# A change to a kernel

A Trainium2 kernel in Tile. Each change is traced through the code before it is run; then its result is given, and at the end why.

## The inputs

From the reference program:

~~~python
D_MODEL = 2048
BATCH = 1
SEQ = 256
DEPTH = 2
N_HEADS = 16
HEAD_DIM = D_MODEL // N_HEADS
D_FF = 4 * D_MODEL
N_META = 16
BLOCK = 128
N_A_LAYERS = DEPTH // 2
N_B_LAYERS = DEPTH - N_A_LAYERS
RMS_EPS = 1e-6
FGATE_BIAS_LO = 1.0
FGATE_BIAS_HI = 6.0
kernel_name = "yoco_fox_stickbreak_hybrid"
_drawn_inputs = setup_inputs
def setup_inputs(seed: int = 0) -> dict:
    key = jax.random.key(seed)
    ks = jax.random.split(key, 16)
    f32 = jnp.float32
    d_in_scale = D_MODEL ** -0.5
    x = jax.random.normal(ks[0], (BATCH, SEQ, D_MODEL), f32)
    meta_tokens = jax.random.normal(ks[1], (N_META, D_MODEL), f32)
    norm_attn = 1.0 + 0.02 * jax.random.normal(ks[2], (DEPTH, D_MODEL), f32)
    norm_mlp = 1.0 + 0.02 * jax.random.normal(ks[3], (DEPTH, D_MODEL), f32)
    w_up = jax.random.normal(ks[4], (DEPTH, D_MODEL, D_FF), f32) * d_in_scale
    w_down = jax.random.normal(ks[5], (DEPTH, D_FF, D_MODEL), f32) * (D_FF ** -0.5)
    fox_w_in = jax.random.normal(ks[6], (N_A_LAYERS, D_MODEL, 3 * D_MODEL + N_HEADS), f32) * d_in_scale
    fox_b_f = (jnp.linspace(FGATE_BIAS_LO, FGATE_BIAS_HI, N_HEADS, dtype=f32)[None, :]
               + 0.1 * jax.random.normal(ks[7], (N_A_LAYERS, N_HEADS), f32))
    fox_w_o = jax.random.normal(ks[8], (N_A_LAYERS, D_MODEL, D_MODEL), f32) * d_in_scale
    kv_norm = 1.0 + 0.02 * jax.random.normal(ks[9], (D_MODEL,), f32)
    w_kv = jax.random.normal(ks[10], (D_MODEL, 2 * D_MODEL), f32) * d_in_scale
    sb_w_q = jax.random.normal(ks[11], (N_B_LAYERS, D_MODEL, D_MODEL), f32) * d_in_scale
    sb_w_o = jax.random.normal(ks[12], (N_B_LAYERS, D_MODEL, D_MODEL), f32) * d_in_scale
    final_norm = 1.0 + 0.02 * jax.random.normal(ks[13], (D_MODEL,), f32)
    return {"x": x, "meta_tokens": meta_tokens, "norm_attn": norm_attn, "norm_mlp": norm_mlp,
            "w_up": w_up, "w_down": w_down, "fox_w_in": fox_w_in, "fox_b_f": fox_b_f,
            "fox_w_o": fox_w_o, "kv_norm": kv_norm, "w_kv": w_kv, "sb_w_q": sb_w_q,
            "sb_w_o": sb_w_o, "final_norm": final_norm}
def setup_inputs(seed=0):
    import zlib
    import numpy as np
    out = dict(_drawn_inputs(seed))
    spreads = {}
    factors = {'norm_attn': 4.969, 'kv_norm': 6.2, 'final_norm': 7.708, 'norm_mlp': 3.262}
    for name, (base, spread) in spreads.items():
        noise = np.random.default_rng([zlib.crc32(name.encode()), seed]).standard_normal(out[name].shape)
        drawn = base * np.exp(spread * noise) if base else spread * noise
        out[name] = __import__('jax').numpy.asarray(drawn.astype(out[name].dtype))
    for name, factor in factors.items():
        out[name] = (out[name] * factor).astype(out[name].dtype)
    return out
~~~

## The kernel

This version passes the check below.

~~~python
import math
from contextlib import ExitStack
import concourse.bass as bass
import concourse.tile as tile
from concourse import mybir
from concourse._compat import with_exitstack
from concourse.masks import make_identity
F32 = mybir.dt.float32
F32R = mybir.dt.float32r
AF = mybir.ActivationFunctionType
ALU = mybir.AluOpType
AX = mybir.AxisListType
P = 128
D = 2048
NC = D // P
M = 16
S = 256
T = M + S
EPS = 1e-6
BIG = 1.0e30
QSCALE = 1.0 / math.sqrt(P)
N_FF = 4
ROWS = {0: (48, 368), M: (0, 320)}
XROW = 640
G_A0, G_M0, G_KV, G_A1, G_M1, G_FIN = range(6)
@with_exitstack
def yoco_kernel(ctx: ExitStack, tc: tile.TileContext, hT_in, gains, b_f, w_f, w_qkv0, w_o0, w_up, w_dn,
                w_kv, w_q1, w_o1, outT):
    nc = tc.nc
    const = ctx.enter_context(tc.tile_pool(name="const", bufs=1))
    wraw = ctx.enter_context(tc.tile_pool(name="wraw", bufs=4))
    align = ctx.enter_context(tc.tile_pool(name="align", bufs=1))
    wspl = ctx.enter_context(tc.tile_pool(name="wspl", bufs=4))
    xs = ctx.enter_context(tc.tile_pool(name="xs", bufs=2))
    tmp = ctx.enter_context(tc.tile_pool(name="tmp", bufs=2))
    att = ctx.enter_context(tc.tile_pool(name="att", bufs=2))
    pacc = ctx.enter_context(tc.tile_pool(name="pacc", bufs=4, space=bass.MemoryType.PSUM))
    patt = ctx.enter_context(tc.tile_pool(name="patt", bufs=4, space=bass.MemoryType.PSUM))
    nc.scalar.preload_act_table_set("natural_log_exp_and_others")
    hT = const.tile([P, NC, T], F32, name="hT")
    g_sb = const.tile([P, 6, NC], F32, name="g_sb")
    bf_sb = const.tile([NC, 1], F32, name="bf_sb")
    mean_w = const.tile([P, P], F32, name="mean_w")
    nc.vector.memset(mean_w, 1.0 / D)
    idle = patt.tile([P, 512], F32, tag="patt", name="idle")
    for _ in range(9):
        nc.tensor.matmul(idle[:, :P], mean_w, mean_w, start=True, stop=True)
    ident = const.tile([P, P], F32, name="ident")
    make_identity(nc, ident)
    nones = const.tile([P, P], F32, name="nones")
    nc.vector.memset(nones, -1.0)
    nones_r = const.tile([P, P], F32R, name="nones_r")
    nc.vector.tensor_copy(nones_r, nones)
    ntri = const.tile([P, P], F32, name="ntri")
    nc.gpsimd.memset(ntri, -1.0)
    nc.gpsimd.affine_select(out=ntri, in_=ntri, compare_op=ALU.is_ge, fill=0.0, base=0,
                            pattern=[[-1, P]], channel_multiplier=1)
    ntri_r = const.tile([P, P], F32R, name="ntri_r")
    nc.vector.tensor_copy(ntri_r, ntri)
    maskA = const.tile([P, 416], F32, name="maskA")
    nc.gpsimd.memset(maskA, 0.0)
    nc.gpsimd.affine_select(out=maskA[:, 0:144], in_=maskA[:, 0:144], compare_op=ALU.is_ge, fill=BIG,
                            base=M, pattern=[[-1, 144]], channel_multiplier=1)
    nc.gpsimd.affine_select(out=maskA[:, 144:416], in_=maskA[:, 144:416], compare_op=ALU.is_ge, fill=BIG,
                            base=M + P, pattern=[[-1, T]], channel_multiplier=1)
    maskM = const.tile([P, 4, 32], F32, name="maskM")
    nc.gpsimd.memset(maskM, 0.0)
    nc.gpsimd.affine_select(out=maskM, in_=maskM, compare_op=ALU.is_ge, fill=BIG, base=0,
                            pattern=[[-32, 4], [-1, 32]], channel_multiplier=1)
    nc.gpsimd.affine_select(out=maskM, in_=maskM, compare_op=ALU.is_ge, fill=BIG, base=31,
                            pattern=[[32, 4], [0, 32]], channel_multiplier=-1)
    maskB = const.tile([P, 400], F32, name="maskB")
    nc.gpsimd.memset(maskB, 0.0)
    nc.gpsimd.affine_select(out=maskB[:, 0:256], in_=maskB[:, 0:256], compare_op=ALU.is_gt, fill=-BIG,
                            base=M, pattern=[[1, 256]], channel_multiplier=-1)
    nc.gpsimd.affine_select(out=maskB[:, 256:400], in_=maskB[:, 256:400], compare_op=ALU.is_gt, fill=-BIG,
                            base=0, pattern=[[1, 144]], channel_multiplier=-1)
    maskC = const.tile([P, 4, M], F32, name="maskC")
    nc.gpsimd.memset(maskC, 0.0)
    nc.gpsimd.affine_select(out=maskC, in_=maskC, compare_op=ALU.is_gt, fill=-BIG, base=M,
                            pattern=[[32, 4], [1, M]], channel_multiplier=-1)
    nc.gpsimd.affine_select(out=maskC, in_=maskC, compare_op=ALU.is_ge, fill=-BIG, base=-M,
                            pattern=[[-32, 4], [0, M]], channel_multiplier=1)
    maskD = const.tile([P, 8, M], F32, name="maskD")
    nc.gpsimd.memset(maskD, 1.0)
    nc.gpsimd.affine_select(out=maskD, in_=maskD, compare_op=ALU.is_ge, fill=0.0, base=0,
                            pattern=[[-M, 8], [0, M]], channel_multiplier=1)
    nc.gpsimd.affine_select(out=maskD, in_=maskD, compare_op=ALU.is_ge, fill=0.0, base=M - 1,
                            pattern=[[M, 8], [0, M]], channel_multiplier=-1)
    pad = align.tile([P, 32], F32, name="pad")
    nc.gpsimd.memset(pad, 0.0)
    eps_sb = pad[:, 31:32]
    nc.gpsimd.memset(eps_sb, EPS)
    class Split:
        def __init__(self, label, t0):
            n = T - t0
            self.t0 = t0
            rows = xs.tile([P, NC * XROW + 64], F32R, tag="x", name=f"x_{label}")
            hi, lo = ROWS[t0]
            rows = rows[:, hi:hi + NC * XROW].rearrange("p (c t) -> p c t", c=NC)
            d = lo - hi
            self.hi, self.lo = rows[:, :, :n], rows[:, :, d:d + n]
            if t0:
                self.wide = rows[:, :, :n + 6]
                nc.gpsimd.tensor_copy(rows[:, :, n:n + 6], pad[:, :6].unsqueeze(1).to_broadcast([P, NC, 6]))
    def split_chunk(sp, gi, c):
        g = g_sb[:, gi, c:c + 1]
        nc.scalar.activation(sp.hi[:, c], hT[:, c, sp.t0:], AF.Copy, scale=g)
        nc.vector.scalar_tensor_tensor(out=sp.lo[:, c], in0=hT[:, c, sp.t0:], scalar=g,
                                       in1=sp.hi[:, c].bitcast(F32), op0=ALU.mult, op1=ALU.subtract)
    class Norm:
        def __init__(self, label, t0):
            self.label, self.t0 = label, t0
            self.acc = tmp.tile([P, T], F32, tag="ssq", bufs=1, name=f"ssq_{label}")
        def add(self, c):
            t0 = self.t0
            if c == 0:
                nc.scalar.activation(self.acc[:, t0:], hT[:, c, t0:], AF.Square)
                return
            sq = tmp.tile([P, T], F32, tag="sq", name=f"sq_{self.label}_{c}")
            nc.scalar.activation(sq[:, t0:], hT[:, c, t0:], AF.Square)
            nc.vector.tensor_tensor(out=self.acc[:, t0:], in0=self.acc[:, t0:], in1=sq[:, t0:], op=ALU.add)
        def finish(self):
            n = T - self.t0
            ps = patt.tile([P, 512], F32, tag="patt", name=f"pms_{self.label}")
            nc.tensor.matmul(ps[:, :n], mean_w, self.acc[:, self.t0:], start=True, stop=True)
            a = tmp.tile([P, T], F32, tag="sq", name=f"rs_a_{self.label}")
            y = tmp.tile([P, T], F32, tag="rs_y", bufs=1, name=f"rs_y_{self.label}")
            t = tmp.tile([P, T], F32, tag="sq", name=f"rs_t_{self.label}")
            r = tmp.tile([P, T], F32, tag="rstd", name=f"rstd_{self.label}")
            nc.vector.tensor_scalar(a[:, :n], ps[:, :n], EPS, None, op0=ALU.add)
            nc.scalar.activation(y[:, :n], a[:, :n], AF.Ln)
            nc.scalar.activation(y[:, :n], y[:, :n], AF.Exp, scale=-0.5)
            nc.vector.tensor_tensor(out=t[:, :n], in0=y[:, :n], in1=y[:, :n], op=ALU.mult)
            nc.vector.tensor_tensor(out=t[:, :n], in0=t[:, :n], in1=a[:, :n], op=ALU.mult)
            nc.vector.tensor_scalar(t[:, :n], t[:, :n], -0.5, 1.5, op0=ALU.mult, op1=ALU.add)
            nc.vector.tensor_tensor(out=r[:, self.t0:], in0=y[:, :n], in1=t[:, :n], op=ALU.mult)
            return r
    uid = [0]
    queued, pinned = [], [False]
    def gemm_matmul(*args, **kw):
        ins = nc.tensor.matmul(*args, **kw).ins
        if queued and pinned[0]:
            tc.add_manual_dep(ins, queued[0].name, mybir.DependencyInfo(mybir.DependencyClass.NoSync,
                                                                        mybir.DependencyReason.DATA))
        queued[:] = [ins]
    def gemm_group(wblk, sp, t0, evac, before={}, after={}, load_x=None):
        uid[0] += 1
        u = uid[0]
        accs = [pacc.tile([P, 512], F32, tag="acc", name=f"acc_{u}_{m}") for m in range(4)]
        n = T - t0
        for kb in range(4):
            src_w = wblk[kb].rearrange("p (k c) -> p k c", k=4)
            if kb in before:
                before[kb]()
            piece = 1 if load_x is not None and kb < 2 else 2
            raws = [wraw.tile([P, 2, 512], F32, tag="raw", name=f"raw_{u}_{kb}_{hf}") for hf in range(2)]
            for k0 in range(0, 4, piece):
                if load_x is not None:
                    load_x(range(4 * kb + k0, 4 * kb + k0 + piece))
                if load_x is not None and kb == k0 == 0:
                    for c0 in (0, 256):
                        nc.scalar.dma_start(raws[0][:, 0, c0:c0 + 256], src_w[:, 0, c0:c0 + 256])
                else:
                    nc.sync.dma_start(raws[k0 // 2][:, k0 % 2:k0 % 2 + piece], src_w[:, k0:k0 + piece])
            parts = []
            for hf in range(2):
                whi, wlo = (wspl.tile([P, 2, 576], F32R, tag=f"w{x}", name=f"w{x}_{u}_{kb}_{hf}") for x in ("hi", "lo"))
                o = 16 if t0 else 0
                whi, wlo = whi[:, :, o:o + 512], wlo[:, :, o:o + 512]
                boxes = [(o, piece, 0, 512) for o in range(0, 2, piece)]
                if load_x is not None and kb == hf == 0:
                    boxes[:1] = [(0, 1, 0, 256), (0, 1, 256, 512)]
                for o, no, c0, c1 in boxes:
                    src = raws[hf][:, o:o + no, c0:c1]
                    hp, lp = whi[:, o:o + no, c0:c1], wlo[:, o:o + no, c0:c1]
                    on_act = nc.scalar.activation(hp, src, AF.Copy)
                    on_dve = nc.vector.tensor_tensor(out=lp, in0=src, in1=hp.bitcast(F32), op=ALU.subtract)
                parts.append((whi, wlo))
            if kb in after:
                with tc.issue_after(on_act.ins), tc.issue_after(on_dve.ins):
                    after[kb]()
            if load_x is not None and kb == 0:
                runs = [([kc], range(4)) for kc in range(4)]
            elif kb in (0, 3):
                runs = [(range(4), [m]) for m in range(4)]
            else:
                runs = [(range(2 * hf, 2 * hf + 2), range(4)) for hf in range(2)]
            pinned[0] = load_x is None
            for kcs, ms in runs:
                pairs = ((0, sp.hi), (0, sp.lo), (1, sp.hi))
                if t0:
                    products = [(kc, m, *pair) for pair in pairs for kc in kcs for m in ms]
                else:
                    products = [(kc, m, *pair) for m in ms for kc in kcs for pair in pairs]
                left = {m: 3 * len(kcs) for m in ms}
                wide = [(0, 0, 0), (1, 0, 1), (2, 1, 1)] if t0 and u % 4 == 1 else []
                for kc, m, part, x in products:
                    first, left[m] = kb == kc == 0 and left[m] == 3 * len(kcs), left[m] - 1
                    nw = n
                    if m == 3 and x is sp.hi and (kb, kc, part) in wide:
                        x, nw = sp.wide, n + 6
                    gemm_matmul(accs[m][:, :nw], parts[kc // 2][part][:, kc % 2, m * P:(m + 1) * P], x[:, 4 * kb + kc],
                                start=first, stop=kb == kc == 3 and left[m] == 0)
                if kb == 3:
                    for m in ms:
                        evac(m, accs[m][:, :n])
    def residual_add(c, acc, t0, t1=T):
        nc.vector.tensor_tensor(out=hT[:, c, t0:t1], in0=acc, in1=hT[:, c, t0:t1], op=ALU.add)
    norm = Norm("a0", 0)
    xa = Split("a0", 0)
    box = {}
    def load_x(chunks):
        c0, n = chunks[0], len(chunks)
        nc.sync.dma_start(hT[:, c0:c0 + n, :], hT_in[:, c0:c0 + n, :])
        if c0 == 0:
            nc.sync.dma_start(g_sb, gains)
        for c in chunks:
            split_chunk(xa, G_A0, c)
    def first_norm(kb):
        if kb == 1:
            box["wf"] = load_gates()
        for c in range(4 * kb, 4 * kb + 4):
            norm.add(c)
    fq_sb = const.tile([P, 2, NC], F32, name="fq_sb")
    fqm_sb = const.tile([P, 4], F32, name="fqm_sb")
    f_dram = tc.dram_tile([NC, T], F32, name="f_dram")
    def load_gates():
        nc.scalar.dma_start(bf_sb, b_f)
        wf_sb = att.tile([P, NC, NC], F32, tag="v_sb", name="wf_sb")
        wf = att.tile([P, NC, 2 * NC], F32R, tag="v_sb", name="wf")
        nc.scalar.dma_start(wf_sb, w_f)
        nc.scalar.activation(wf[:, :, :NC], wf_sb, AF.Copy)
        nc.vector.tensor_tensor(out=wf[:, :, NC:], in0=wf_sb, in1=wf[:, :, :NC].bitcast(F32), op=ALU.subtract)
        both = att.tile([P, P], F32, tag="pk", name="both")[:2 * NC, :NC]
        nc.vector.tensor_tensor(out=both, in0=ident[:2 * NC, :NC], in1=ident[:2 * NC, NC:2 * NC], op=ALU.add)
        return wf, both
    def gate_products():
        wf, _ = box["wf"]
        pf = box["pf"] = patt.tile([P, 512], F32, tag="patt", name="pf")
        for k in range(NC):
            nc.tensor.matmul(pf[:2 * NC, :T], wf[:, k, :], xa.hi[:, k], start=k == 0, stop=False)
            nc.tensor.matmul(pf[:2 * NC, :T], wf[:, k, :], xa.lo[:, k], start=False, stop=k == NC - 1)
    def forget_gates(rstd):
        parts = tmp.tile([P, T], F32, tag="relu", name="parts")[:2 * NC]
        nc.vector.tensor_tensor(out=parts, in0=box["pf"][:2 * NC, :T], in1=rstd[:2 * NC, :], op=ALU.mult)
        pf = patt.tile([P, 512], F32, tag="patt", name="pf_sum")
        nc.tensor.matmul(pf[:NC, :T], box["wf"][1], parts, start=True, stop=True)
        fx = tmp.tile([P, T], F32, tag="relu", name="fx")[:NC]
        fe = tmp.tile([P, T], F32, tag="u2", name="fe")[:NC]
        fc = tmp.tile([P, T], F32, tag="relu", name="fc")[:NC]
        nc.vector.tensor_scalar(fx, pf[:NC, :T], bf_sb, None, op0=ALU.add)
        nc.scalar.activation(fe, fx, AF.Abs)
        nc.scalar.activation(fe, fe, AF.Exp, scale=-1.0)
        nc.scalar.activation(fe, fe, AF.Ln, bias=1.0)
        nc.vector.scalar_tensor_tensor(out=fx, in0=fx, scalar=0.0, in1=fe, op0=ALU.min, op1=ALU.subtract)
        nc.vector.memset(fe, 0.0)
        nc.vector.tensor_tensor_scan(out=fc, data0=fx, data1=fe, initial=0.0, op0=ALU.add, op1=ALU.add)
        pf = patt.tile([P, 512], F32, tag="patt", name="pfq")
        for b in range(2):
            nc.tensor.transpose(pf[:, b * NC:(b + 1) * NC], fc[:, M + b * P:M + (b + 1) * P], ident[:NC, :NC])
        nc.vector.tensor_copy(fq_sb, pf[:, :2 * NC].rearrange("p (b h) -> p b h", b=2))
        nc.scalar.dma_start(f_dram, fc)
        for g in range(4):
            nc.scalar.dma_start(fqm_sb[:, g:g + 1], f_dram[4 * g:4 * g + 4, :32].rearrange("h (t o) -> h t o", o=1))
    def split(hl, src):
        nc.scalar.activation(hl[:, 0], src, AF.Copy)
        nc.vector.tensor_tensor(out=hl[:, 1], in0=src, in1=hl[:, 0].bitcast(F32), op=ALU.subtract)
    def token_major(vT, pr, t0, label):
        pv = patt.tile([P, 2, 2, P], F32, tag="patt", name=f"pv_{label}")
        for i in range(2):
            for b in range(2):
                nc.tensor.transpose(pv[:, i, b, :], vT[:, 2 * pr + i, t0 + b * P:t0 + b * P + P], ident)
        v0 = att.tile([P, 2, 2, P], F32R, tag="v_sb", name=f"v0_{label}")
        v1 = tmp.tile([P, T], F32, tag="u2", name=f"v1_{label}")[:, :2 * P].rearrange("p (i d) -> p i d", i=2)
        split(v0, pv[:, :, 0, :])
        nc.scalar.copy(v1, pv[:, :, 1, :])
        return v0, v1
    def by_parts(out, a, b, start, stop=False):
        for k, (i, j) in enumerate(((0, 0), (0, 1), (1, 0))):
            nc.tensor.matmul(out, a[i], b[j], start=start and k == 0, stop=stop and k == 2)
    def weighted(po, v0, p0, i):
        by_parts(po[:, i, :], [v0[:, k, i, :] for k in range(2)], [p0[:, k, i, :] for k in range(2)], i == 0)
    def packed(src, label):
        n = src.shape[2]
        t = att.tile([P, P], F32, tag="pk", name=f"pk_{label}")[:, :4 * n]
        nc.gpsimd.tensor_copy(t.rearrange("p (h t) -> p h t", h=4), src)
        return t
    def corners(a, b, label):
        t = att.tile([P, P], F32, tag="pk", name=f"pk_{label}")
        for i, src in enumerate((a, b)):
            nc.gpsimd.tensor_copy(t.rearrange("p (h c t) -> p h c t", h=4, c=2)[:, :, i, :], src)
        return t
    def put_split(sp, h, nh, t, n, src):
        hi, lo = (x[:, h:h + nh, t - sp.t0:t - sp.t0 + n] for x in (sp.hi, sp.lo))
        nc.scalar.activation(hi, src, AF.Copy)
        nc.vector.tensor_tensor(out=lo, in0=src, in1=hi.bitcast(F32), op=ALU.subtract)
    ao = Split("o0", 0)
    for g in range(4):
        qT = att.tile([P, 4, T], F32, tag="qT", bufs=4, name=f"qT0_{g}")
        kT = att.tile([P, 4, T], F32, tag="kT", bufs=1, name=f"kT0_{g}")
        vT = att.tile([P, 4, T], F32, tag="vT", bufs=1, name=f"vT0_{g}")
        def evac_q(m, acc, qT=qT):
            nc.vector.scalar_tensor_tensor(out=qT[:, m, :], in0=acc, scalar=-QSCALE, in1=box["rstd"],
                                           op0=ALU.mult, op1=ALU.mult)
        def evac_kv(m, acc, t):
            nc.vector.tensor_tensor(out=t[:, m, :], in0=acc, in1=box["rstd"], op=ALU.mult)
        if g == 0:
            gemm_group(w_qkv0[0], xa, 0, lambda m, acc, qT=qT: nc.scalar.copy(qT[:, m, :], acc),
                       after={kb: (lambda kb=kb: first_norm(kb)) for kb in range(4)}, load_x=load_x)
            gate_products()
            box["rstd"] = norm.finish()
            for m in range(4):
                evac_q(m, qT[:, m, :])
            forget_gates(box["rstd"])
        else:
            gemm_group(w_qkv0[3 * g], xa, 0, evac_q)
        fk = att.tile([P, 4, T], F32, tag="qT", bufs=4, name=f"fk_{g}")
        nc.scalar.dma_start(fk, f_dram[4 * g:4 * g + 4, :].unsqueeze(0).to_broadcast([P, 4, T]))
        s = att.tile([P, 4, 416], F32, tag="s", bufs=1, name=f"s_{g}")
        def decays(j):
            for i, (o, n) in enumerate(((0, 144), (144, T))):
                nc.vector.scalar_tensor_tensor(out=s[:, j, o:o + n], in0=fk[:, j, :n],
                                               scalar=fq_sb[:, i, 4 * g + j:4 * g + j + 1],
                                               in1=maskA[:, o:o + n], op0=ALU.subtract, op1=ALU.add)
        gemm_group(w_qkv0[3 * g + 1], xa, 0, lambda m, acc: evac_kv(m, acc, kT),
                   after={j: (lambda j=j: decays(j)) for j in range(4)})
        q2 = att.tile([P, 2, 4, P], F32R, tag="pp", bufs=3, name=f"q2_{g}")
        split(q2, qT[:, :, M + P:])
        for j in range(4):
            h = 4 * g + j
            ps = patt.tile([P, 512], F32, tag="patt", name=f"ps_{h}")
            put_split(ao, h, 1, 0, T, kT[:, j:j + 1, :])
            nc.tensor.matmul(ps[:, 0:144], qT[:, j, M:M + P], kT[:, j, :144], start=True, stop=True)
            by_parts(ps[:, 144:144 + T], [q2[:, k, j, :] for k in range(2)], [ao.hi[:, h], ao.lo[:, h]], True, True)
            st = att.tile([P, 4], F32, tag="st", name=f"st_{h}")
            for i, (o, n) in enumerate(((0, 144), (144, T))):
                nc.vector.tensor_tensor_reduce(out=s[:, j, o:o + n], in0=ps[:, o:o + n], in1=s[:, j, o:o + n],
                                               scale=1.0, scalar=3.0e38, op0=ALU.add, op1=ALU.min,
                                               accum_out=st[:, i:i + 1])
                nc.scalar.activation(s[:, j, o:o + n], s[:, j, o:o + n], AF.Exp, bias=st[:, i:i + 1], scale=-1.0,
                                     accum_out=st[:, 2 + i:3 + i])
            nc.vector.reciprocal(st[:, 2:4], st[:, 2:4])
            for i, (o, n) in enumerate(((0, 144), (144, T))):
                nc.vector.tensor_scalar(s[:, j, o:o + n], s[:, j, o:o + n], st[:, 2 + i:3 + i], None, op0=ALU.mult)
        ps = patt.tile([P, 512], F32, tag="patt", name=f"ps0_{g}")
        nc.tensor.matmul(ps[:, :P], packed(qT[:, :, :32], f"qm_{g}"), kT[:, :, :32], start=True, stop=True)
        s0 = att.tile([P, P], F32, tag="s0", name=f"s0_{g}")
        st = att.tile([P, 4], F32, tag="st", name=f"st0_{g}")
        nc.vector.scalar_tensor_tensor(out=s0.rearrange("p (h k) -> p h k", h=4), in0=fk[:, :, :32],
                                       scalar=fqm_sb[:, g:g + 1], in1=maskM, op0=ALU.subtract, op1=ALU.add)
        nc.vector.tensor_tensor_reduce(out=s0, in0=ps[:, :P], in1=s0, scale=1.0,
                                       scalar=3.0e38, op0=ALU.add, op1=ALU.min, accum_out=st[:, 0:1])
        nc.scalar.activation(s0, s0, AF.Exp, bias=st[:, 0:1], scale=-1.0, accum_out=st[:, 1:2])
        nc.vector.reciprocal(st[:, 1:2], st[:, 1:2])
        nc.vector.tensor_scalar(s0, s0, st[:, 1:2], None, op0=ALU.mult)
        pps = []
        for pr in range(2):
            p0 = att.tile([P, 2, 2, 256], F32R, tag="pp", bufs=3, name=f"p0_{g}_{pr}")
            p1 = tmp.tile([P, T], F32, tag="relu", name=f"p1_{g}_{pr}")[:, :2 * P].rearrange("p (i q) -> p i q", i=2)
            for i in range(2):
                j = 2 * pr + i
                pp = patt.tile([P, 512], F32, tag="patt", name=f"pp_{4 * g + j}")
                nc.tensor.transpose(pp[:, 0:P], s[:, j, 0:P], ident)
                nc.tensor.transpose(pp[:, P:2 * P], s[:, j, 144:144 + P], ident)
                nc.tensor.transpose(pp[:, 2 * P:3 * P], s[:, j, 144 + P:144 + 2 * P], ident)
                split(p0[:, :, i, :], pp[:, :2 * P])
                nc.vector.tensor_copy(p1[:, i, :], pp[:, 2 * P:3 * P])
            pps.append((p0, p1))
        pm = patt.tile([P, 512], F32, tag="patt", name=f"pm_{g}")
        nc.tensor.transpose(pm[:, 0:P], corners(s[:, :, P:144], s[:, :, 400:416], f"sm_{g}"), ident)
        nc.tensor.transpose(pm[:, P:2 * P], s0, ident)
        pm_sb = att.tile([P, 192], F32, tag="pm_sb", bufs=1, name=f"pm_sb_{g}")
        nc.vector.tensor_tensor(out=pm_sb[:, :P].rearrange("p (b q) -> p b q", q=M), in1=maskD, op=ALU.mult,
                                in0=pm[:, P - M:P].unsqueeze(1).to_broadcast([P, 8, M]))
        nc.scalar.copy(pm_sb[:, P:].rearrange("p (h q) -> p h q", h=4),
                       pm[:, P:2 * P].rearrange("p (h q) -> p h q", h=4)[:, :, :M])
        gemm_group(w_qkv0[3 * g + 2], xa, 0, lambda m, acc: evac_kv(m, acc, vT))
        pv = patt.tile([P, 512], F32, tag="patt", name=f"pvm_{g}")
        nc.tensor.transpose(pv[:, :P], packed(vT[:, :, 0:32], f"vm_{g}"), ident)
        nc.tensor.transpose(pv[:, P:2 * P], corners(vT[:, :, P:144], vT[:, :, 256:T], f"vc_{g}"), ident)
        vm_sb = att.tile([P, 2 * P], F32, tag="vm_sb", bufs=1, name=f"vm_sb_{g}")
        nc.scalar.copy(vm_sb, pv[:, :2 * P])
        po = patt.tile([P, 512], F32, tag="patt", name=f"pom_{g}")
        nc.tensor.matmul(po[:, :64], vm_sb[:, :P], pm_sb[:, P:], start=True, stop=True)
        nc.tensor.matmul(po[:, 64:192], vm_sb[:, P:], pm_sb[:, :P], start=True, stop=True)
        put_split(ao, 4 * g, 4, 0, M, po[:, :64].rearrange("p (h q) -> p h q", h=4))
        own = att.tile([P, 8, M], F32, tag="own", bufs=1, name=f"own0_{g}")
        nc.scalar.copy(own, po[:, 64:192].rearrange("p (c q) -> p c q", c=8))
        for pr in range(2):
            (v0, v1), (p0, p1) = token_major(vT, pr, 0, f"0_{g}_{pr}"), pps[pr]
            po = patt.tile([P, 2, 256], F32, tag="patt", name=f"po0_{g}_{pr}")
            for i in range(2):
                weighted(po, v0, p0, i)
                nc.tensor.matmul(po[:, i, P:], v1[:, i, :], p1[:, i, :], start=False, stop=i == 1)
            ends = po.rearrange("p i (c q) -> p (i c) q", c=2)[:, :, P - M:]
            nc.vector.tensor_tensor(out=ends, in0=ends, in1=own[:, 4 * pr:4 * pr + 4], op=ALU.add)
            put_split(ao, 4 * g + 2 * pr, 2, M, S, po)
    def out_proj(w, ao, t0, gi, label):
        norm = Norm(label, t0)
        xm = Split(label, t0)
        for g in range(4):
            def evac(m, acc, g=g):
                c = 4 * g + m
                residual_add(c, acc, t0)
                split_chunk(xm, gi, c)
                norm.add(c)
            gemm_group(w[g], ao, t0, evac)
        return xm, norm
    def mlp(layer, xm, norm, t0, last_evac):
        box = {}
        def get_rstd():
            box["r"] = norm.finish()
        for f in range(N_FF):
            u = Split(f"u{layer}_{f}", t0)
            for g in range(4):
                def evac(m, acc, g=g):
                    c = 4 * g + m
                    r = tmp.tile([P, T], F32, tag="relu", name=f"relu_{layer}_{f}_{c}")
                    u2 = tmp.tile([P, T], F32, tag="u2", name=f"u2_{layer}_{f}_{c}")
                    nc.vector.scalar_tensor_tensor(out=r[:, t0:], in0=acc, scalar=0.0, in1=box["r"][:, t0:],
                                                   op0=ALU.max, op1=ALU.mult)
                    nc.scalar.activation(u2[:, t0:], r[:, t0:], AF.Square)
                    nc.scalar.activation(u.hi[:, c], u2[:, t0:], AF.Copy)
                    nc.vector.tensor_tensor(out=u.lo[:, c], in0=u2[:, t0:], in1=u.hi[:, c].bitcast(F32),
                                            op=ALU.subtract)
                gemm_group(w_up[layer, f, g], xm, t0, evac, {2: get_rstd} if f == g == 0 else {})
            for g in range(4):
                def evac(m, acc, g=g):
                    if layer == 1 and f == N_FF - 1 and g == m == 3:
                        for b in range(2):
                            residual_add(NC - 1, acc[:, b * P:b * P + P], t0 + b * P, t0 + b * P + P)
                    else:
                        residual_add(4 * g + m, acc, t0)
                    if f == N_FF - 1:
                        last_evac(4 * g + m)
                gemm_group(w_dn[layer, f, g], u, t0, evac)
    xm, norm_m = out_proj(w_o0, ao, 0, G_M0, "m0")
    norm1 = Norm("a1", 0)
    def after_layer0(c):
        if c == 0:
            box["xq"] = Split("a1", M)
        split_chunk(box["xq"], G_A1, c)
        norm1.add(c)
    mlp(0, xm, norm_m, 0, after_layer0)
    xq = box["xq"]
    xc = Split("kv", 0)
    def get_rstd1():
        box["rstd"] = norm1.finish()
    qT1 = [att.tile([P, 4, T], F32, tag="qT", bufs=4, name=f"qT1_{g}") for g in range(4)]
    for g in range(4):
        def evac_q1(m, acc, g=g):
            q = qT1[g][:, m, :S]
            nc.vector.scalar_tensor_tensor(out=q, in0=acc, scalar=QSCALE, in1=box["rstd"][:, M:],
                                           op0=ALU.mult, op1=ALU.mult)
        def split_c(kb, g=g):
            for c in ([4 * kb + g - 1] if g < 3 else [4 * kb + 2, 4 * kb + 3]):
                split_chunk(xc, G_KV, c)
        gemm_group(w_q1[g], xq, M, evac_q1, {2: get_rstd1} if g == 0 else {},
                   after={kb: (lambda kb=kb: split_c(kb)) for kb in range(4)} if g else {})
    ao = Split("o1", M)
    for g in range(4):
        kT = att.tile([P, 4, T], F32, tag="kT", bufs=1, name=f"kT1_{g}")
        gemm_group(w_kv[2 * g], xc, 0, lambda m, acc: evac_kv(m, acc, kT))
        q = qT1[g]
        def softplus(e, z):
            nc.scalar.activation(e, z, AF.Abs)
            nc.scalar.activation(e, e, AF.Exp, scale=-1.0)
            nc.scalar.activation(e, e, AF.Ln, bias=1.0)
            nc.vector.scalar_tensor_tensor(out=e, in0=z, scalar=0.0, in1=e, op0=ALU.max, op1=ALU.add)
        pz = patt.tile([P, 512], F32, tag="patt", name=f"pzc_{g}")
        nc.tensor.matmul(pz[:, :64], packed(kT[:, :, 240:T], f"kc_{g}"), q[:, :, 240:S], start=True, stop=True)
        zc = att.tile([P, 64], F32, tag="s0", name=f"zc_{g}")
        ec = att.tile([P, 64], F32, tag="ec", name=f"ec_{g}")
        nc.vector.tensor_tensor(out=zc, in0=pz[:, :64], in1=maskC.rearrange("p h q -> p (h q)"), op=ALU.add)
        softplus(ec, zc)
        pt = patt.tile([P, 512], F32, tag="patt", name=f"ptc_{g}")
        nc.tensor.matmul(pt[:, :64], ntri, ec, start=True, stop=True)
        nc.tensor.matmul(pt[:, 64:128], nones, ec, start=True, stop=True)
        nc.vector.tensor_tensor(out=zc, in0=pt[:, :64], in1=zc, op=ALU.add)
        nc.scalar.activation(zc, zc, AF.Exp)
        sc = att.tile([P, 4, M], F32, tag="sc", name=f"sc_{g}")
        nc.vector.tensor_copy(sc, pt[:, 64:128].rearrange("p (h q) -> p h q", h=4))
        def pp_tile(dtype, name):
            t = att.tile([P, 2, 2, 256], dtype, tag="pp", bufs=3, name=name)
            return t.rearrange("p a i q -> p (a i q)")[:, :832].rearrange("p (i q) -> p i q", i=2)[:, :, :400]
        k0 = att.tile([P, 4, T], F32R, tag="vT", bufs=1, name=f"k0_{g}")
        k0 = k0.rearrange("p h t -> p (h t)")[:, :1024].rearrange("p (a h t) -> p a h t", a=2, h=4)
        split(k0, kT[:, :, 0:P])
        put_split(ao, 4 * g, 4, M, S, q[:, :, :S])
        z = att.tile([P, 4, 416], F32, tag="s", bufs=1, name=f"z_{g}")
        for pr in range(2):
            zp = z[:, 2 * pr:2 * pr + 2, :400]
            pa = patt.tile([P, 2, 256], F32, tag="patt", name=f"pza_{g}_{pr}")
            pb = patt.tile([P, 2, 256], F32, tag="patt", name=f"pzb_{g}_{pr}")
            for i in range(2):
                j = 2 * pr + i
                by_parts(pa[:, i, :], [k0[:, k, j, :] for k in range(2)],
                         [x[:, 4 * g + j] for x in (ao.hi, ao.lo)], True, True)
                nc.tensor.matmul(pb[:, i, :144], kT[:, j, P:2 * P], q[:, j, 112:S], start=True, stop=True)
            nc.vector.tensor_tensor(out=zp[:, :, 0:256], in0=pa, op=ALU.add,
                                    in1=maskB[:, 0:256].unsqueeze(1).to_broadcast([P, 2, 256]))
            nc.vector.tensor_tensor(out=zp[:, :, 256:400], in0=pb[:, :, :144], op=ALU.add,
                                    in1=maskB[:, 256:400].unsqueeze(1).to_broadcast([P, 2, 144]))
            e = pp_tile(F32, f"e_{g}_{pr}")
            e_hi = pp_tile(F32R, f"eh_{g}_{pr}")
            e_lo = pp_tile(F32R, f"el_{g}_{pr}")
            softplus(e, zp)
            nc.scalar.activation(e_hi, e, AF.Copy)
            nc.vector.tensor_tensor(out=e_lo, in0=e, in1=e_hi.bitcast(F32), op=ALU.subtract)
            pa = patt.tile([P, 2, 256], F32, tag="patt", name=f"pta_{g}_{pr}")
            pb = patt.tile([P, 2, 256], F32, tag="patt", name=f"ptb_{g}_{pr}")
            nc.tensor.matmul(pa, ntri_r, e_hi[:, :, 0:256], start=True, stop=False)
            nc.tensor.matmul(pa, ntri_r, e_lo[:, :, 0:256], start=False, stop=False)
            nc.tensor.matmul(pa[:, :, 112:], nones_r, e_hi[:, :, 256:400], start=False, stop=False)
            nc.tensor.matmul(pa[:, :, 112:], nones_r, e_lo[:, :, 256:400], start=False, stop=True)
            nc.tensor.matmul(pb[:, :, :144], ntri_r, e_hi[:, :, 256:400], start=True, stop=False)
            nc.tensor.matmul(pb[:, :, :144], ntri_r, e_lo[:, :, 256:400], start=False, stop=True)
            for t in (240, 384):
                nc.vector.tensor_tensor(out=zp[:, :, t:t + M], in0=zp[:, :, t:t + M],
                                        in1=sc[:, 2 * pr:2 * pr + 2, :], op=ALU.add)
            nc.vector.tensor_tensor(out=zp[:, :, 0:256], in0=pa, in1=zp[:, :, 0:256], op=ALU.add)
            nc.vector.tensor_tensor(out=zp[:, :, 256:400], in0=pb[:, :, :144], in1=zp[:, :, 256:400], op=ALU.add)
        ps = []
        for pr in range(2):
            zp = z[:, 2 * pr:2 * pr + 2, :400]
            nc.scalar.activation(zp, zp, AF.Exp)
            p0 = att.tile([P, 4, T], F32R, tag=("kT", "qT")[pr], bufs=(1, 4)[pr], name=f"p01_{g}_{pr}")
            p0 = p0.rearrange("p h t -> p (h t)")[:, :1024].rearrange("p (a i q) -> p a i q", a=2, i=2)
            split(p0, zp[:, :, 0:256])
            ps.append(p0)
        vT = att.tile([P, 4, T], F32, tag="vT", bufs=1, name=f"vT1_{g}")
        gemm_group(w_kv[2 * g + 1], xc, 0, lambda m, acc: evac_kv(m, acc, vT))
        pv = patt.tile([P, 512], F32, tag="patt", name=f"pvc_{g}")
        nc.tensor.transpose(pv[:, :P], packed(vT[:, :, 240:T], f"vc_{g}"), ident)
        vc_sb = att.tile([P, P], F32, tag="vm_sb", bufs=1, name=f"vc_sb_{g}")
        nc.scalar.copy(vc_sb, pv[:, :P])
        nc.tensor.matmul(pv[:, P:P + 64], vc_sb, zc, start=True, stop=True)
        own = att.tile([P, 8, M], F32, tag="own", bufs=1, name=f"own1_{g}")[:, :4]
        nc.scalar.copy(own, pv[:, P:P + 64].rearrange("p (h q) -> p h q", h=4))
        for pr in range(2):
            v0, v1 = token_major(vT, pr, 0, f"1_{g}_{pr}")
            po = patt.tile([P, 2, 256], F32, tag="patt", name=f"po1_{g}_{pr}")
            for i in range(2):
                j = 2 * pr + i
                weighted(po, v0, ps[pr], i)
                nc.tensor.matmul(po[:, i, 112:], v1[:, i, :], z[:, j, 256:400], start=False, stop=i == 1)
            nc.vector.tensor_tensor(out=po[:, :, 240:], in0=po[:, :, 240:], in1=own[:, 2 * pr:2 * pr + 2], op=ALU.add)
            put_split(ao, 4 * g + 2 * pr, 2, M, S, po)
    xm, norm_m = out_proj(w_o1, ao, M, G_M1, "m1")
    pms = patt.tile([P, 512], F32, tag="patt", name="pms_fin")
    box = {}
    def add_squares(src, first, last, parts=range(2)):
        for b in parts:
            nc.tensor.matmul(pms[:, b:b + 1], src[:, M + b * P:M + (b + 1) * P], mean_w[:, 0:1],
                             start=first and b == 0, stop=last and b == 1)
    normf = Norm("fin", M)
    def last_evac(c):
        if c < NC - 2:
            normf.add(c)
        else:
            if c == NC - 2:
                add_squares(normf.acc, True, False)
            sq = tmp.tile([P, T], F32, tag="sq", name=f"sq_fin_{c}")
            for b in [range(2)] if c < NC - 1 else [[0], [1]]:
                t = slice(M + b[0] * P, M + b[-1] * P + P)
                nc.scalar.activation(sq[:, t], hT[:, c, t], AF.Square)
                add_squares(sq, False, c == NC - 1, b)
        if c < NC - 1:
            nc.scalar.activation(hT[:, c, M:], hT[:, c, M:], AF.Copy, scale=g_sb[:, G_FIN, c:c + 1])
    mlp(1, xm, norm_m, M, last_evac)
    fin = tmp.tile([P, 4, 2], F32, tag="fin", bufs=1, name="fin")
    a, y, t, rs = (fin[:, i, :] for i in range(4))
    nc.scalar.activation(y, pms[:, :2], AF.Ln, bias=eps_sb)
    nc.scalar.activation(y, y, AF.Exp, scale=-0.5)
    nc.vector.tensor_scalar(a, pms[:, :2], EPS, None, op0=ALU.add)
    nc.vector.tensor_tensor(out=t, in0=y, in1=a, op=ALU.mult)
    nc.vector.scalar_tensor_tensor(out=t, in0=t, scalar=-0.5, in1=y, op0=ALU.mult, op1=ALU.mult)
    nc.vector.scalar_tensor_tensor(out=rs, in0=t, scalar=1.5, in1=y, op0=ALU.add, op1=ALU.mult)
    prs = []
    for i in range(2):
        pr = patt.tile([P, 512], F32, tag="patt", name=f"pr_fin_{i}")
        for b in range(2):
            nc.tensor.matmul(pr[:, b * P:(b + 1) * P], rs[:, b:b + 1].to_broadcast([P, P]), ident,
                             start=True, stop=True)
        prs.append(pr[:, :S])
    ob = xs.tile([P, NC * XROW + 64], F32, tag="x", name="ob")[:, :NC * XROW].rearrange("p (c t) -> p c t", c=NC)
    pr_sb = tmp.tile([P, T], F32, tag="relu", name="pr_sb")[:, :S]
    nc.scalar.copy(pr_sb, prs[1])
    for c, n in [(0, 2), (2, 2), (4, 2), (6, 2), (12, 2), (14, 1), (15, 1)]:
        if c == NC - 1:
            nc.vector.scalar_tensor_tensor(out=ob[:, c, :S], in0=hT[:, c, M:], scalar=g_sb[:, G_FIN, c:c + 1],
                                           in1=prs[0], op0=ALU.mult, op1=ALU.mult)
        else:
            nc.vector.tensor_tensor(out=ob[:, c:c + n, :S], in0=hT[:, c:c + n, M:], op=ALU.mult,
                                    in1=prs[0].unsqueeze(1).to_broadcast([P, n, S]))
        nc.sync.dma_start(outT[:, c:c + n, :], ob[:, c:c + n, :S])
    for c in (8, 10):
        nc.gpsimd.tensor_tensor(out=ob[:, c:c + 2, :S], in0=hT[:, c:c + 2, M:], op=ALU.mult,
                                in1=pr_sb.unsqueeze(1).to_broadcast([P, 2, S]))
        nc.scalar.dma_start(outT[:, c:c + 2, :], ob[:, c:c + 2, :S])
def _blocks(w):
    import numpy as np
    n = w.shape[1] // 512
    b = w.reshape(4, 4, P, n, 512).transpose(3, 0, 2, 1, 4)
    return np.ascontiguousarray(b).reshape(n, 4, P, 2048)
def _feature_major(a):
    return a.T.reshape(NC, P, a.shape[0]).transpose(1, 0, 2)
def kernel(x, meta_tokens, norm_attn, norm_mlp, w_up, w_down, fox_w_in, fox_b_f, fox_w_o, kv_norm, w_kv,
           sb_w_q, sb_w_o, final_norm):
    import numpy as np
    import concourse.bacc as bacc
    from concourse.bass_utils import run_bass_kernel_spmd
    f = np.asarray
    x, meta_tokens, norm_attn, norm_mlp = f(x), f(meta_tokens), f(norm_attn), f(norm_mlp)
    w_up, w_down, fox_w_in, w_kv = f(w_up), f(w_down), f(fox_w_in), f(w_kv)
    gains = np.stack([norm_attn[0], norm_mlp[0], f(kv_norm), norm_attn[1], norm_mlp[1], f(final_norm)])
    qkv = _blocks(fox_w_in[0][:, :3 * D]).reshape(3, 4, 4, P, 2048)
    kv = _blocks(w_kv).reshape(2, 4, 4, P, 2048)
    arrays = {
        "hT_in": _feature_major(np.concatenate([meta_tokens, x[0]], axis=0)),
        "gains": gains.reshape(6, NC, P).transpose(2, 0, 1),
        "b_f": f(fox_b_f).reshape(NC, 1),
        "w_f": fox_w_in[0][:, 3 * D:].reshape(NC, P, NC).transpose(1, 0, 2),
        "w_qkv0": qkv.transpose(1, 0, 2, 3, 4).reshape(12, 4, P, 2048),
        "w_o0": _blocks(f(fox_w_o)[0]),
        "w_up": np.stack([_blocks(w).reshape(4, 4, 4, P, 2048) for w in w_up]),
        "w_dn": np.stack([[_blocks(w[i * D:(i + 1) * D]) for i in range(N_FF)] for w in w_down]),
        "w_kv": kv.transpose(1, 0, 2, 3, 4).reshape(8, 4, P, 2048),
        "w_q1": _blocks(f(sb_w_q)[0]),
        "w_o1": _blocks(f(sb_w_o)[0]),
    }
    arrays = {k: np.ascontiguousarray(v) for k, v in arrays.items()}
    nc = bacc.Bacc("TRN2", target_bir_lowering=False, num_devices=1, dynamic_dma_scratch_size=1024)
    args = [nc.dram_tensor(k, v.shape, mybir.dt.from_np(v.dtype), kind="ExternalInput").ap()
            for k, v in arrays.items()]
    out = nc.dram_tensor("outT", (P, NC, S), F32, kind="ExternalOutput").ap()
    with tile.TileContext(nc, schedule_with_timeline_sim=True) as tc:
        yoco_kernel(tc, *args, out)
    r = run_bass_kernel_spmd(nc, [arrays], core_ids=[0])
    got = r.results[0]["outT"]
    return np.ascontiguousarray(got.transpose(2, 1, 0).reshape(1, S, D))
~~~

## The check

Each version is built for the chip and then run in the instruction-level simulator with its race detector on. The run must end, and the outputs must be finite and agree with the reference within bounds. A version can fail by a data race, a semaphore race, a deadlock, NaN or inf, wrong values, a read of memory that it has not written, or a refusal by the build. The simulator fills memory that was never written with NaN and refuses most reads of bytes that still belong to an earlier tile. Tile gives a tile its slot at its first write; tiles of one tag take their slots in the order in which the code first writes them, while other ready work may be reordered; a deadlock over slots is found when the kernel is built.

## Change 1, to the kernel above

~~~diff
--- before.py
+++ after.py
@@ -228,22 +228,25 @@
     def load_gates():
         nc.scalar.dma_start(bf_sb, b_f)
         wf_sb = att.tile([P, NC, NC], F32, tag="v_sb", name="wf_sb")
-        wf = att.tile([P, NC, 2 * NC], F32R, tag="v_sb", name="wf")
+        wf = att.tile([P, NC, 2 * NC], F32, tag="v_sb", name="wf")
         nc.scalar.dma_start(wf_sb, w_f)
-        nc.scalar.activation(wf[:, :, :NC], wf_sb, AF.Copy)
-        nc.vector.tensor_tensor(out=wf[:, :, NC:], in0=wf_sb, in1=wf[:, :, :NC].bitcast(F32), op=ALU.subtract)
-        both = att.tile([P, P], F32, tag="pk", name="both")[:2 * NC, :NC]
-        nc.vector.tensor_tensor(out=both, in0=ident[:2 * NC, :NC], in1=ident[:2 * NC, NC:2 * NC], op=ALU.add)
+        nc.vector.memset(wf[:, :, NC:], 0.0)
+        nc.vector.tensor_tensor(out=wf[:, :, :NC], in0=wf_sb, in1=g_sb[:, G_A0, :].unsqueeze(2).to_broadcast([P, NC, NC]), op=ALU.mult)
+        both = att.tile([P, P], F32, tag="pk", name="both")[:, :32]
+        nc.vector.tensor_tensor(out=both, in0=ident[:, :32], in1=ident[:, 32:64], op=ALU.add)
+        for i in (2, 3):
+            nc.vector.tensor_tensor(out=both, in0=both, in1=ident[:, 32 * i:32 * i + 32], op=ALU.add)
+        both = both[:, :NC]
         return wf, both
     def gate_products():
         wf, _ = box["wf"]
         pf = box["pf"] = patt.tile([P, 512], F32, tag="patt", name="pf")
         for k in range(NC):
-            nc.tensor.matmul(pf[:2 * NC, :T], wf[:, k, :], xa.hi[:, k], start=k == 0, stop=False)
-            nc.tensor.matmul(pf[:2 * NC, :T], wf[:, k, :], xa.lo[:, k], start=False, stop=k == NC - 1)
+            nc.tensor.matmul(pf[32 * (k % 4):32 * (k % 4) + 32, :T], wf[:, k, :], hT[:, k, :],
+                             start=k < 4, stop=k >= NC - 4)
     def forget_gates(rstd):
-        parts = tmp.tile([P, T], F32, tag="relu", name="parts")[:2 * NC]
-        nc.vector.tensor_tensor(out=parts, in0=box["pf"][:2 * NC, :T], in1=rstd[:2 * NC, :], op=ALU.mult)
+        parts = tmp.tile([P, T], F32, tag="relu", name="parts")
+        nc.vector.tensor_tensor(out=parts, in0=box["pf"][:, :T], in1=rstd, op=ALU.mult)
         pf = patt.tile([P, 512], F32, tag="patt", name="pf_sum")
         nc.tensor.matmul(pf[:NC, :T], box["wf"][1], parts, start=True, stop=True)
         fx = tmp.tile([P, T], F32, tag="relu", name="fx")[:NC]
~~~

### Trace

1. The diff, in order.
 - `wf` changes from F32R to F32, same tag `v_sb`, same shape [128, 16, 32].
 - The ScalarE copy and the subtraction become a memset of columns 16..31 and a product of `wf_sb` with `g_sb[:, G_A0, :]`.
 - `both` (tag `pk`) grows from 32 partitions to 128, and is built by three adds over `ident`.
 - `gate_products` goes from 32 matmuls on `xa.hi`/`xa.lo` into partitions 0..31 to 16 matmuls on `hT`, with output at partition 32*(k%4) of the `pf` bank.
 - `parts` (tag `relu`) now covers 128 partitions and reads all of `pf` and `rstd`.

2. Do the weights still mean the same thing? `w_f` arrives as `reshape(NC, P, NC).transpose(1, 0, 2)`, so `wf_sb[p, k, h]` is feature 128k+p, head h. The gains arrive as `reshape(6, NC, P).transpose(2, 0, 1)`, so `g_sb[p, 0, k]` is the gain of the same feature. `g_sb[:, G_A0, :]` is [128, 16]. After `unsqueeze(2)` it is [128, 16, 1], broadcast along heads to [128, 16, 16]. Element [p, k, h] therefore becomes w·gain. Formerly `xa.hi + xa.lo` was hT·gain, multiplied by w in hi and lo columns. The sum over features of w·gain·hT is unchanged, and the gain is applied once because the moving operand is now raw `hT`.

3. Are the new inputs written before they are read? `load_x` with `c0 == 0` issues `nc.sync.dma_start(g_sb, gains)` at kb 0. `load_gates` is called from `first_norm` with kb == 1, which is traced later, so the read after write is a tracked dependency. `wf_sb` is filled by `nc.scalar.dma_start(wf_sb, w_f)` before the product. `wf` columns 0..15 come from the product and 16..31 from the memset, so all 32 columns that `wf[:, k, :]` reads are written.

4. Slots of `v_sb`, two buffers: `wf_sb` is first written by the DMA and `wf` by the memset, in that code order. Can the pair block? `wf_sb` is released after the product and `wf` after the k = 15 matmul; neither needs a later tile of the tag. `v0_0_0` comes much later. The byte size of `wf` is 16·32·4 = 2048, as before. No growth and no cycle.

5. Is the `hT` used here still the input? The first writer after the load is `residual_add` in `out_proj`, traced long after `gate_products`. All 16 chunks are loaded in `gemm_group(..., load_x=load_x)`, since kb 0..3 covers chunks 0..15. The later write must wait for these reads, and Tile tracks that.

6. The matmul loop by hand. k=0 writes partitions 0..31 with start; k=1 writes 32..63, k=2 writes 64..95 and k=3 writes 96..127, each with start. k=7 writes 96..127 without start. k=12..15 carry stop, one per quadrant. Each quadrant thus receives four chunks: quadrant 0 gets 0, 4, 8, 12 and quadrant 3 gets 3, 7, 11, 15. Every chunk occurs once.

7. Does the start of k=1 clear the written-bits of k=0's group? All four share one 2 KiB bank. The Trainium skill's PSUM page states that `first_mm` clears the bank times the 32-partition quadrants written, and that groups in different quadrants of one bank are independent. Each output has exactly 32 columns of weights, so it covers exactly one quadrant and no partial quadrant is left with stale bits. k=4 then finds quadrant 0's bits set and adds. If the scheduler interleaves quadrants differently, the sums stay independent; matmuls of one quadrant write overlapping bytes and keep their order.

8. Is the placement legal? Outputs start at 0, 32, 64 and 96 with 32 partitions each, the column-tile positions in the Trainium skill's TensorE page. The contraction spans all 128 partitions from partition 0, so there is only one row tile; the warning against different row tiles in one bank is not met. The same page's note about quadrant 3 concerns an `xbus_sel` setting that moved out of LDWEIGHTS and MATMUL on trn2; it gives no rule against output at partition 96. Would the dtype prevent column tiling? The PSUM page says float32r matmuls force `col_grp=0xf`, but here both operands are plain F32, so that case does not arise. Whether the builder has a further rule for fp32 with a 32-column tile the Trainium skill does not say; a small doubt remains. The moving width is 272 and the output is 1088 bytes, within the bank.

9. The reduction weights. `both[p, q]` starts as ident[p, q] + ident[p, 32+q], then adds ident[p, 64+q] and ident[p, 96+q] for i = 2 and 3. It is 1 where p mod 32 equals q. `both[:, :NC]` is [128, 16], selecting p = q, 32+q, 64+q, 96+q for q < 16. For head 5 it selects rows 5, 37, 69 and 101, the four partial sums. Rows 16..31 of each quadrant are selected by nothing. The in-place adds use identical input and output patterns, and all inputs start at partition 0, so no quadrant mismatch occurs. `ident` was written by `make_identity` across 128 columns.

10. Could an unselected row inject NaN? A zero weight times NaN would. Rows such as 16..31 of `pf` come from zero weights times finite `hT`, giving 0 with start clearing the group. All four quadrants are written over columns 0..271 before `parts` reads `pf[:, :T]`. `rstd` is written as `r[:, self.t0:]` with t0 = 0 over all 128 partitions, from `ps` made with the 128-column `mean_w`. So `parts` is fully finite.

11. The read of `pf` has one PSUM input and one SBUF input on VectorE, which is legal, and it overlaps four matmul regions. It depends on every quadrant's last matmul, so a bank conflict with k = 12..15 is excluded by tracked waits. `parts` is [128, 272], and the sum matmul contracts 128 rows into `pf[:16]`, matching `fx`'s 16 partitions.

12. Tags `relu` and `pk`: `parts`, `fx`, `fc` keep their order and `parts` is released after `pf_sum` before `fc` needs the slot. `both` keeps its slot until that same matmul. Both full tiles were already [P, ...], so no space is added.

13. Engine neighbours: the removed ScalarE copy fed only the old subtraction. The new VectorE work lies inside `tc.issue_after(on_dve.ins)`; its inputs come from DMAs, `make_identity` and earlier VectorE work, none waiting on later VectorE work. No cycle forms. Precision does not fall: the fp32 products replace hi/lo float32r products.

14. Weighing: no fault was found. The riskiest new access is the four interleaved accumulation groups in one PSUM bank, closed by `start=k < 4` with `pf[32 * (k % 4):32 * (k % 4) + 32, :T]`, one full quadrant per group. The remaining doubt is a builder rule on fp32 column tiles. The forecast is that the version passes.

Verdict before the run: it passes the check (chance of passing: 86 in 100).

### Result

The version passed the check. It also gave the right result on a Trainium2 chip.

## Why change 1 passed

A near version read memory that it had not written, or went out of bounds:

~~~text
RuntimeError: Attempt to read data for psum tensor pf_525 (id: 6) accessed memory that's partially uninitialized
~~~

From that version to this one:

~~~diff
--- before.py
+++ after.py
@@ -229,7 +229,8 @@
         nc.scalar.dma_start(bf_sb, b_f)
         wf_sb = att.tile([P, NC, NC], F32, tag="v_sb", name="wf_sb")
-        wf = att.tile([P, NC, NC], F32, tag="v_sb", name="wf")
+        wf = att.tile([P, NC, 2 * NC], F32, tag="v_sb", name="wf")
         nc.scalar.dma_start(wf_sb, w_f)
-        nc.vector.tensor_tensor(out=wf, in0=wf_sb, in1=g_sb[:, G_A0, :].unsqueeze(2).to_broadcast([P, NC, NC]), op=ALU.mult)
+        nc.vector.memset(wf[:, :, NC:], 0.0)
+        nc.vector.tensor_tensor(out=wf[:, :, :NC], in0=wf_sb, in1=g_sb[:, G_A0, :].unsqueeze(2).to_broadcast([P, NC, NC]), op=ALU.mult)
         both = att.tile([P, P], F32, tag="pk", name="both")[:, :32]
         nc.vector.tensor_tensor(out=both, in0=ident[:, :32], in1=ident[:, 32:64], op=ALU.add)
@@ -242,5 +243,5 @@
         pf = box["pf"] = patt.tile([P, 512], F32, tag="patt", name="pf")
         for k in range(NC):
-            nc.tensor.matmul(pf[32 * (k % 4):32 * (k % 4) + NC, :T], wf[:, k, :], hT[:, k, :],
+            nc.tensor.matmul(pf[32 * (k % 4):32 * (k % 4) + 32, :T], wf[:, k, :], hT[:, k, :],
                              start=k < 4, stop=k >= NC - 4)
     def forget_gates(rstd):
~~~

The easiest place to break is `in0=box["pf"][:, :T]`, which reads all 128 partitions of `pf`, while the gates need only 16 rows in each quadrant. The matmuls fill the rest because `wf` is [P, NC, 2 * NC]: 32 stationary columns write 32 partitions at `32 * (k % 4)`, and `nc.vector.memset(wf[:, :, NC:], 0.0)` makes the spare 16 rows exact zeros.

The near version had a [P, NC, NC] `wf` and wrote only `32 * (k % 4) + NC`. Partitions 16..31, 48..63, 80..95 and 112..127 of the bank stayed unwritten, 64 in all. Its message says a read of psum tensor `pf_525` met partially uninitialized memory. The reader is the product that makes `parts`: it is the only instruction that reads the tile named `pf`, and the two versions do not differ there. Zeros in `both` would not clear a NaN from those rows.

The second risk is four accumulation groups in one bank. The Trainium skill's PSUM page says `first_mm` clears per bank and quadrant, so `start=k < 4` clears each quadrant once, and the later three matmuls of each quadrant add. `both` then sums rows h, 32+h, 64+h and 96+h. The rule that decides the near case comes from the message and the stated check; the written rows come from the code.

The trace in hindsight. The forecast was right. Step 10 decided it, with step 7 for the accumulation: all four quadrants are written over columns 0..271 before the full read.

Step 13 is false in "The removed ScalarE copy fed only the old subtraction": it wrote `wf[:, :, :NC]`, which the old gate matmuls also read through `wf[:, k, :]`. Those matmuls are rewritten too, so nothing is lost. Step 4 misnames a tile: "`v0_0_0` comes much later" should read `v0_0_0_0`, from `f"v0_{label}"` with label `0_0_0`.

The build and the chip run settle step 8's doubt about fp32 matmuls with 32 stationary columns at partitions 32, 64 and 96. Step 14 ranked the bank sharing first; the near run shows the full-partition read was the place that broke.

To carry over. When partial sums are spread over the four PSUM quadrants and then read as one 128-partition tile, check that the stationary operand's column count fills every partition read, with zeros in the unused columns. Check also that each quadrant's first matmul, and only that one, has start.
